# A change to a kernel

A Trainium2 kernel in Tile. Each change is traced through the code before it is run; then its result is given, and at the end why.

## The inputs

From the reference program:

~~~python
D_MODEL = 1024
BATCH = 1
SEQ = 1024
DEPTH = 1
GRID_W = 64
CTX_LEN = 256
HEAD_DIM = 64
A_HEADS = 8
A_KV_HEADS = 2
A_GROUPS = A_HEADS // A_KV_HEADS
B_HEADS = 8
B_KV_HEADS = 2
B_GROUPS = B_HEADS // B_KV_HEADS
WINDOW = 128
BLOCK = 128
ROPE_THETA = 10000.0
D_FF = 2816
CONV_WIDTH = 3
LN_EPS = 1e-5
QK_EPS = 1e-6
N_MOD = 6
DEEPNORM_ALPHA = (2.0 * DEPTH) ** 0.25
DEEPNORM_BETA = (8.0 * DEPTH) ** -0.25
OFF_QA = 0
OFF_KA = OFF_QA + A_HEADS * HEAD_DIM
OFF_VA = OFF_KA + A_KV_HEADS * HEAD_DIM
OFF_QB = OFF_VA + A_KV_HEADS * HEAD_DIM
OFF_KB = OFF_QB + B_HEADS * HEAD_DIM
OFF_VB = OFF_KB + B_KV_HEADS * HEAD_DIM
OFF_GA = OFF_VB + B_KV_HEADS * HEAD_DIM
OFF_GB = OFF_GA + D_MODEL
IN_COLS = OFF_GB + D_MODEL
kernel_name = "hybrid_window_axial_gqa_convffn_dit_layer"
_drawn_inputs = setup_inputs
def setup_inputs(seed: int = 0) -> dict:
    key = jax.random.key(seed)
    ks = jax.random.split(key, 24)
    f32 = jnp.float32
    def normal(k, shape, scale):
        return jax.random.normal(k, shape, f32) * scale
    L = DEPTH
    return {
        "x": normal(ks[0], (BATCH, SEQ, D_MODEL), 1.0),
        "c": normal(ks[1], (BATCH, D_MODEL), 1.0),
        "ctx": normal(ks[2], (BATCH, CTX_LEN, D_MODEL), 1.0),
        "c_ctx": normal(ks[3], (D_MODEL,), 1.0),
        "w_mod": normal(ks[4], (L, D_MODEL, N_MOD * D_MODEL), 0.5 * D_MODEL ** -0.5),
        "b_mod": normal(ks[5], (L, N_MOD * D_MODEL), 0.02),
        "w_in": normal(ks[6], (L, D_MODEL, IN_COLS), D_MODEL ** -0.5),
        "b_in": normal(ks[7], (L, IN_COLS), 0.02),
        "attn_sink": normal(ks[8], (L, A_HEADS), 0.5),
        "q_norm_g": 1.0 + normal(ks[9], (L, HEAD_DIM), 0.05),
        "k_norm_g": 1.0 + normal(ks[10], (L, HEAD_DIM), 0.05),
        "w_branch_a": normal(ks[11], (L, A_HEADS * HEAD_DIM, D_MODEL), (A_HEADS * HEAD_DIM) ** -0.5),
        "w_branch_b": normal(ks[12], (L, B_HEADS * HEAD_DIM, D_MODEL), (B_HEADS * HEAD_DIM) ** -0.5),
        "w_out": normal(ks[13], (L, D_MODEL, D_MODEL), DEEPNORM_BETA * D_MODEL ** -0.5),
        "ln1_g": 1.0 + normal(ks[14], (L, D_MODEL), 0.05),
        "ln1_b": normal(ks[15], (L, D_MODEL), 0.02),
        "w_up": normal(ks[16], (L, D_MODEL, 2 * D_FF), D_MODEL ** -0.5),
        "conv_w": normal(ks[17], (L, CONV_WIDTH, 2 * D_FF), CONV_WIDTH ** -0.5),
        "conv_b": normal(ks[18], (L, 2 * D_FF), 0.02),
        "w_down": normal(ks[19], (L, D_FF, D_MODEL), DEEPNORM_BETA * D_FF ** -0.5),
        "ln2_g": 1.0 + normal(ks[20], (L, D_MODEL), 0.05),
        "ln2_b": normal(ks[21], (L, D_MODEL), 0.02),
    }
def setup_inputs(seed=0):
    import zlib
    import numpy as np
    out = dict(_drawn_inputs(seed))
    spreads = {}
    factors = {'ctx': 8.0,
     'c_ctx': 4.175,
     'b_mod': 6.204,
     'b_in': 8.0,
     'attn_sink': 8.0,
     'q_norm_g': 8.0,
     'k_norm_g': 8.0,
     'w_branch_a': 3.036,
     'ln1_b': 2.857,
     'conv_b': 8.0,
     'ln2_b': 2.756}
    for name, (base, spread) in spreads.items():
        noise = np.random.default_rng([zlib.crc32(name.encode()), seed]).standard_normal(out[name].shape)
        drawn = base * np.exp(spread * noise) if base else spread * noise
        out[name] = jnp.asarray(drawn.astype(out[name].dtype))
    for name, factor in factors.items():
        out[name] = (out[name] * factor).astype(out[name].dtype)
    return out
~~~

## The kernel

This version passes the check below. Parts that the changes do not touch are left out, as marked.

~~~python
from contextlib import ExitStack
import concourse.bass as bass
import concourse.tile as tile
from concourse import mybir
from concourse._compat import with_exitstack
F32 = mybir.dt.float32
R32 = mybir.dt.float32r
AF = mybir.ActivationFunctionType
ALU = mybir.AluOpType
AX = mybir.AxisListType
P = 128
D = 1024
T = 1024
NC = 256
KT = 8
NT = 8
HD = 64
NK = T + NC
FF = 2816
NF = FF // P
GRID = 64
LN_EPS = 1e-5
QK_EPS = 1e-6
ALPHA = 2.0 ** 0.25
HALF = 512
POOL_LO = 3
LAG = 2
SPAN = 0.8
VOFF = 0.0
UHE = lambda nc, gv: nc.vector if gv else nc.gpsimd
WDL = lambda nc: nc.vector
GL = lambda nc: nc.gpsimd
VSPAN = 1.0
VSC = 0, 2
@with_exitstack
def layer_kernel(
    ctx: ExitStack,
    tc: tile.TileContext,
    xT, ctxT, c_row, cc_row, wmodT, bmod, w_kv, w_qa, w_qb, w_g, b_kv, b_qa, b_qb, b_g,
    sink, qg, kg, w_a, w_b, w_out, ln1, ln2, w_up, conv, convb, w_dn,
    rope_c, rope_s, ident_in, mask_in, out,
):
    nc = tc.nc
    PSUM = bass.MemoryType.PSUM
    def split(src, hi, lo, hi_eng, lo_eng):
        if hi_eng is nc.scalar:
            nc.scalar.copy(hi, src)
        elif hi_eng is nc.gpsimd:
            nc.gpsimd.tensor_scalar(out=hi, in0=src, scalar1=1.0, scalar2=0.0, op0=ALU.mult, op1=ALU.add)
        else:
            hi_eng.tensor_copy(hi, src)
        lo_eng.tensor_tensor(out=lo, in0=src, in1=hi.bitcast(F32), op=ALU.subtract)
    def mm3(ps, a, b, start, stop):
        nc.tensor.matmul(ps, a[0], b[0], start=start, stop=False)
        nc.tensor.matmul(ps, a[0], b[1], start=False, stop=False)
        nc.tensor.matmul(ps, a[1], b[0], start=False, stop=stop)
    const = ctx.enter_context(tc.tile_pool(name="const", bufs=1, side="left"))
    def ctile(shape, dt, name):
        return const.tile(shape, dt, tag=name, name=name)
# ... lines 60 to 62 left out
    modc = ctile([P, 48], F32, "modc")
# ... lines 64 to 71 left out
    lnx = ctile([P, 32], F32, "lnx")
    cvw = ctile([P, 2 * NF, 3], F32, "cvw")
    cvb = ctile([P, 2 * NF], F32, "cvb")
    onec = ctile([P, 1], F32, "onec")
    onesf = ctile([P, P], F32, "onesf")
    mhalf = ctile([P, 8], F32, "mhalf")
# ... lines 78 to 80 left out
    hp = tc.alloc_tile_pool(name="hp", bufs=1, side="left", reuse_waits="tile")
    def ht(name, shape=(P, T), dt=F32):
        return hp.tile(list(shape), dt, tag="H", name=name, bufs=19)
    ph1 = tc.alloc_tile_pool(name="ph1", bufs=1, side="right", reuse_waits="tile")
    ps1 = tc.alloc_tile_pool(name="ps1", bufs=8, space=PSUM, reuse_waits="tile")
    def acc_tile(name, dt=F32):
        return ps1.tile([P, 512], dt, tag="acc", name=name)
    ropec = ph1.tile([P, NT, HD], F32, tag="ropec", name="ropec")
    ropes = ph1.tile([P, NT, HD], F32, tag="ropes", name="ropes")
    gcol = ph1.tile([P, 2, HD], F32, tag="gcol", name="gcol")
    def pw(name, shape=(P, 512), dt=F32):
        return ph1.tile(list(shape), dt, tag="pw", name=name, bufs=6)
    def raw(name):
        return ph1.tile([P, 512], F32, tag="raw", name=name, bufs=3)
    def wsplit(wr, nm):
        wh = ph1.tile([P, 512], R32, tag="wp", name=f"wh{nm}", bufs=8)
        wl = ph1.tile([P, 512], R32, tag="wp", name=f"wl{nm}", bufs=8)
        split(wr, wh, wl, nc.scalar, nc.vector)
        return wh, wl
    def bias_tile(src, nm):
        b = ph1.tile([P, 512], F32, tag="bias", name=nm, bufs=2)
        nc.sync.dma_start(b, src.partition_broadcast(P))
        return b
    hTp = tc.alloc_tile_pool(name="hTp", bufs=1, side="right", reuse_waits="tile")
# ... lines 105 to 111 left out
    Q = {}
    acc = [acc_tile(f"q1acc{t}") for t in range(NT)]
    for k in range(KT):
# ... lines 115 to 126 left out
        for j in (0, 1):
            col = j * 8 + k
            junk = ph1.tile([P, D], mybir.dt.bfloat16, tag="junk", name=f"junk{j}_{k}")
# ... lines 130 to 133 left out
        nc.scalar.activation(x, x, AF.Identity, bias=modc[:, k:k + 1], scale=modc[:, 8 + k:9 + k])
        hh = hTp.tile([P, T], R32, tag="hT", name=f"hh{k}", bufs=16)
        hl = hTp.tile([P, T], R32, tag="hT", name=f"hl{k}", bufs=16)
# ... lines 137 to 162 left out
    def bc(ap, H):
        return ap.unsqueeze(1).to_broadcast([P, H, HD])
    def rope(eng, dst, src, H, cs, sn, nm, t1=None, t2=None):
        if t1 is None:
            t1, t2 = pw(f"rt1{nm}"), pw(f"rt2{nm}")
        eng.tensor_tensor(out=t1.rearrange("p (h d) -> p h d", d=HD), in0=src.rearrange("p (h d) -> p h d", d=HD),
                          in1=bc(cs, H), op=ALU.mult)
        sv = src.rearrange("p (h r a f) -> p h r a f", r=2, a=2, f=16)
        tv = t2.rearrange("p (h r a f) -> p h r a f", r=2, a=2, f=16)
        sg = sn.rearrange("p (r a f) -> p r a f", r=2, a=2)
        for a in (0, 1):
            eng.tensor_tensor(out=tv[:, :, :, a, :], in0=sv[:, :, :, 1 - a, :],
                              in1=sg[:, :, a, :].unsqueeze(1).to_broadcast([P, H, 2, 16]), op=ALU.mult)
        eng.tensor_tensor(out=dst, in0=t1, in1=t2, op=ALU.add)
    def gfold(dst, gi, t, eng):
        eng.tensor_tensor(out=dst[:, 0], in0=ropec[:, t], in1=gcol[:, gi], op=ALU.mult)
        sv = ropes[:, t].rearrange("p (r a f) -> p r a f", r=2, a=2)
        gv = gcol[:, gi].rearrange("p (r a f) -> p r a f", r=2, a=2)
        dv = dst[:, 1].rearrange("p (r a f) -> p r a f", r=2, a=2)
        for a in (0, 1):
            eng.tensor_tensor(out=dv[:, :, a, :], in0=sv[:, :, a, :], in1=gv[:, :, 1 - a, :], op=ALU.mult)
    def rms(x3, H, nm, sq=None):
        if sq is None:
            sq = pw(f"sq{nm}")
        nc.scalar.activation(sq.rearrange("p (h d) -> p h d", d=HD), x3, AF.Square)
        ss = ph1.tile([P, 8], F32, tag="ss", name=f"ss{nm}", bufs=2)[:, 0:H]
        nc.vector.tensor_reduce(out=ss, in_=sq.rearrange("p (h d) -> p h d", d=HD), axis=AX.X, op=ALU.add)
        nc.vector.tensor_scalar(out=ss, in0=ss, scalar1=1.0 / HD, scalar2=QK_EPS, op0=ALU.mult, op1=ALU.add)
        nc.gpsimd.tensor_tensor(out=ss, in0=ss, in1=mhalf[:, 0:H], op=ALU.pow)
        nc.vector.tensor_tensor(out=x3, in0=x3, in1=ss.unsqueeze(2).to_broadcast([P, H, HD]), op=ALU.mult)
    def q_evac(br, acc, bias):
        for t in range(NT):
            if t % 2 == 0:
                qq = ht(f"Q{br}_{t}", (P, 2, 512))
            q = qq[:, t % 2]
            if br == 0:
                nc.vector.scalar_tensor_tensor(out=q, in0=acc[t], scalar=0.125, in1=bias, op0=ALU.mult, op1=ALU.add)
            else:
                nc.vector.tensor_tensor(out=q, in0=acc[t], in1=bias, op=ALU.add)
            Q[br, t] = q
    def qpost(br, t):
        q = Q[br, t]
        if br == 0:
            cs, sn = ropec[:, t], ropes[:, t]
        else:
            tb = ph1.tile([P, 2, HD], F32, tag="tb", name=f"tbq{t}", bufs=2)
            gfold(tb, 0, t, nc.gpsimd)
            rms(q.rearrange("p (h d) -> p h d", d=HD), 8, f"q{t}")
            cs, sn = tb[:, 0], tb[:, 1]
        rope(nc.gpsimd if t % 3 == 2 else nc.vector, q, q, 8, cs, sn, f"q{br}_{t}")
# ... lines 213 to 225 left out
    KL = [ht(f"KL{h}", dt=R32) for h in range(4)]
    KC = ht("KC", (P, 4, NC), R32)
    VT = [ht(f"VT{t}", (P, 2, 4, P), R32) for t in range(5)]
    bias_kv = bias_tile(b_kv, "bias_kv")
    def kv_post(t, kv):
# ... lines 231 to 238 left out
        if t < NT:
            tb = ph1.tile([P, 2, HD], F32, tag="tb", name=f"tbk{t}", bufs=2)
# ... lines 241 to 256 left out
    def kv_group(tiles, nm, side):
        acc = {t: acc_tile(f"kvacc{t}") for t in tiles}
        for k in range(KT):
# ... lines 260 to 262 left out
            if NT in tiles:
                cx = ph1.tile([P, NC], F32, tag="cx", name=f"cx{k}", bufs=2)
                nc.sync.dma_start(cx, ctxT[k])
                nc.scalar.activation(cx, cx, AF.Identity, bias=modx[:, k:k + 1], scale=modx[:, 8 + k:9 + k])
                ch = ph1.tile([P, NC], R32, tag="ch", name=f"ch{k}", bufs=4)
                cl = ph1.tile([P, NC], R32, tag="ch", name=f"cl{k}", bufs=4)
# ... lines 269 to 280 left out
        for t in tiles:
            kv = ph1.tile([P, 512], F32, tag="kv", name=f"kv{t}", bufs=6)
# ... lines 283 to 292 left out
    opool = tc.alloc_tile_pool(name="opool", bufs=1, side="right", reuse_waits="tile")
    O = {}
    def otile(br, hf, hl, g):
        key = br, hf, hl, g
        if key not in O:
            O[key] = opool.tile([P, 2, HALF], R32, tag="O", name="O%d%d%d%d" % key, bufs=12)
        return O[key]
    att = tc.alloc_tile_pool(name="att", bufs=1, side="right", reuse_waits="tile")
    ps2 = tc.alloc_tile_pool(name="ps2", bufs=1, space=PSUM, reuse_waits="tile")
    npt = [0]
    maskr = att.tile([P, 2, P], R32, tag="mask", name="maskr")
    mtmp = att.tile([P, 2, P], F32, tag="ot", name="mtmp")
    nc.sync.dma_start(mtmp.rearrange("p a b -> p (a b)"), mask_in)
    nc.vector.tensor_copy(maskr, mtmp)
    def pt_tile(name, dt=F32):
        return ps2.tile([P, 512], dt, tag="pt", name=name, bufs=4)
    def s_tile(name):
        return ps2.tile([P, 512], F32, tag="s", name=name, bufs=3)
    def p_tile(name):
        return att.tile([P, 512], F32, tag="p", name=name, bufs=17)
    def small(name, shape):
        return att.tile(list(shape), F32, tag=name.split("_")[0], name=name,
                        bufs=3 if name[:2] in ("nm", "sm") else 2)
    class Unit:
        def __init__(self, br, i, g):
            self.br, self.i, self.g = br, i, g
            self.nm = f"{br}_{i}_{g}"
            if br == 1:
                self.chunks = [(0, 512), (512, 512)]
                self.kt = list(range(10))
            else:
                w = [j for j in (i - 1, i, i + 1) if 0 <= j < NT]
                self.chunks = [(w[0] * P, len(w) * P)]
                self.kt = w + [8, 9]
            self.nc_ = len(self.chunks) + 1
            self.pc = {}
        def qprep(self):
            nm = self.nm
            q3 = Q[self.br, self.i][:, self.g * 256:(self.g + 1) * 256].rearrange("p (h d) -> p h d", d=HD)
            qs = att.tile([P, 4, P], R32, tag="qs", name=f"qs{nm}", bufs=1)
            split(q3, qs[:, :, 0:HD], qs[:, :, HD:P], nc.gpsimd, nc.gpsimd)
            tr = pt_tile(f"qtr{nm}", R32)
            for h in range(4):
                nc.tensor.transpose(tr[:, h * P:(h + 1) * P], qs[:, h], identr)
            q1 = att.tile([P, 512], R32, tag="q1", name=f"q1{nm}", bufs=2)
            q2 = att.tile([P, 512], R32, tag="q2", name=f"q2{nm}", bufs=2)
            nc.scalar.copy(q1, tr)
            nc.vector.tensor_copy(q2[0:HD], q1[HD:P])
            nc.vector.tensor_copy(q2[HD:P], q1[0:HD])
            self.q = q1, q2
        def qk(self, o, h, ks, stop=True):
            hs = slice(h * P, (h + 1) * P)
            nc.tensor.matmul(o, self.q[0][:, hs], ks, start=True, stop=False)
            nc.tensor.matmul(o, self.q[1][:, hs], ks, start=False, stop=stop)
        def begin(self):
            self.nmx = small(f"nmx_{self.nm}", (P, 4, 3))
            self.sm = small(f"sm_{self.nm}", (P, 4, 3))
        def soft(self, s, p, h, c, W):
            nc.scalar.activation(p, s, AF.Exp, bias=self.nmx[:, h, c:c + 1], accum_out=self.sm[:, h, c:c + 1])
        def lat(self, h, c):
            k0, w = self.chunks[c]
# ... lines 354 to 370 left out
        def cxp(self, pr):
            kh = self.br * 2 + self.g
            c = self.nc_ - 1
            s = s_tile(f"s{self.nm}_x{pr}")
            for a in range(2):
                self.qk(s[:, a * NC:(a + 1) * NC], pr * 2 + a, KC[:, kh])
            nc.vector.reduce_max(self.nmx[:, pr * 2:pr * 2 + 2, c], s.rearrange("p (a b) -> p a b", a=2), axis=AX.X,
                                 negate=True)
            p = p_tile(f"p{self.nm}_x{pr}")
            for a in range(2):
                self.soft(s[:, a * NC:(a + 1) * NC], p[:, a * NC:(a + 1) * NC], pr * 2 + a, c, NC)
                self.pc[pr * 2 + a, c] = p[:, a * NC:(a + 1) * NC]
        def norm(self):
            C = self.nc_
# ... lines 385 to 409 left out
        def score_steps(self):
            steps = [self.begin]
            for pr in range(2):
                for h in (pr * 2, pr * 2 + 1):
                    for c in range(self.nc_ - 1):
                        steps.append(lambda h=h, c=c: self.lat(h, c))
                steps.append(lambda pr=pr: self.cxp(pr))
            steps.append(self.norm)
            return steps
        def pslice(self, h, n):
            if n >= len(self.kt) - 2:
                m = n - len(self.kt) + 2
                return self.pc[h, self.nc_ - 1][:, m * P:(m + 1) * P]
            return self.pc[h, n // 4][:, (n % 4) * P:(n % 4 + 1) * P]
        def value_steps(self):
# ... lines 425 to 428 left out
            def tr_step(n):
# ... lines 430 to 432 left out
                hi = att.tile([P, 512], R32, tag="pth", name=f"pth{nm}_{n}", bufs=4)
                lo = att.tile([P, 512], R32, tag="ptl", name=f"ptl{nm}_{n}", bufs=4)
                npt[0] += 1
                if self.br and npt[0] % POOL_LO == 0:
                    rw = att.tile([P, 512], F32, tag="ptr", name=f"prw{nm}_{n}", bufs=2)
# ... lines 438 to 443 left out
            def av_step(n):
                if n == 0:
                    self.av = ps2.tile([P, 512], F32, tag="av", name=f"av{nm}")
                hi, lo = parts.pop(n)
                v = VT[kt[n] // 2][:, kt[n] % 2, vh]
                nc.tensor.matmul(self.av, v, hi, start=n == 0, stop=False)
                nc.tensor.matmul(self.av, v, lo, start=False, stop=n == last)
            def out_step():
                av = self.av
                up = att.tile([HD, 512], F32, tag="up", name=f"up{nm}", bufs=1)
                nc.scalar.copy(up, av[HD:P])
                ot = att.tile([P, 2, P], F32, tag="ot", name=f"ot{nm}", bufs=1)
                for h in range(2):
                    nc.vector.tensor_tensor(out=ot[h * HD:(h + 1) * HD],
                                            in0=av[0:HD].rearrange("p (a b q) -> p a b q", b=2, q=P)[:, :, h],
                                            in1=up.rearrange("p (a b q) -> p a b q", b=2, q=P)[:, :, h], op=ALU.add)
                hf = self.i // 4
                qs = slice((self.i % 4) * P, (self.i % 4 + 1) * P)
                split(ot, otile(self.br, hf, 0, self.g)[:, :, qs], otile(self.br, hf, 1, self.g)[:, :, qs],
                      nc.gpsimd, nc.gpsimd)
            steps = []
            for n in range(last + 1 + LAG):
                def f(n=n):
                    if n <= last:
                        tr_step(n)
                    if n >= LAG:
                        av_step(n - LAG)
                    if n == last + LAG:
                        out_step()
                steps.append(f)
            return steps
    bT = {}
    def branch_steps(br, wsrc, halves, wpool):
        steps = []
        w = {}
        def ld(f2, key):
            r = wpool.tile([P, 8, P], F32, tag="wraw", name=f"rwb{br}_{key}", bufs=1)
            nc.sync.dma_start(r, wsrc[f2])
            h = wpool.tile([P, 8, P], R32, tag="whl", name=f"hwb{br}_{key}", bufs=2)
            l = wpool.tile([P, 8, P], R32, tag="whl", name=f"lwb{br}_{key}", bufs=2)
            split(r, h, l, nc.gpsimd, nc.gpsimd)
            w[f2] = h, l
        def grp(f, hf, mk):
            if (br, f) not in bT:
                bT[br, f] = ht(f"bT{br}_{f}")
            wh, wl = w[f // 2]
            ps = mk(f"b{br}_{f}_{hf}")
            for j in range(4):
                k = (f % 2) * 4 + j
                a = O[br, hf, 0, j // 2][:, j % 2], O[br, hf, 1, j // 2][:, j % 2]
                mm3(ps, (wh[:, k], wl[:, k]), a, j == 0, j == 3)
            nc.scalar.copy(bT[br, f][:, hf * HALF:(hf + 1) * HALF], ps)
        for f2 in range(4):
            steps.append(lambda f2=f2: ld(f2, f"{f2}_{halves[0]}"))
            for f in (2 * f2, 2 * f2 + 1):
                for hf in halves:
                    steps.append(lambda f=f, hf=hf: grp(f, hf, pt_tile))
        return steps
    units = [Unit(br, i, g) for br in (0, 1) for i in range(NT) for g in range(2)]
    units[0].qprep()
    units[1].qprep()
    fill = []
    nu = len(units)
    vq = []
    for u in range(nu + 1):
        vs = []
        while vq and (vq[0] <= u - 2 or vq[0] >= 16 or u >= 17):
            vs += units[vq.pop(0)].value_steps()
        ss = []
        if u < nu:
            ss = units[u].score_steps()
            if u + 2 < nu:
                ss.append(units[u + 2].qprep)
        if u == 18:
            fill += branch_steps(0, w_a, (0, 1), att)
        if u == 26:
            fill += branch_steps(1, w_b, (0,), att)
        nf = 0
        if u >= 18:
            left = (26 if u < 26 else 33) - u
            nf = -(-len(fill) // left)
        fs = [fill.pop(0) for _ in range(nf)]
        tot = max(len(vs), len(ss), 1)
        seq = []
        for lst, of, sp in ((ss, 0.0, SPAN), (vs, VOFF, VSPAN), (fs, 0.0, 1.0)):
            for n, st_ in enumerate(lst):
                seq.append((of + sp * (n + 0.5) / len(lst), st_))
        for _, st_ in sorted(seq, key=lambda e: e[0]):
            st_()
        if u < nu:
            vq.append(u)
    for st_ in branch_steps(1, w_b, (1,), att):
        st_()
    ps2.release()
    att.release()
    post = tc.alloc_tile_pool(name="post", bufs=1, side="left", reuse_waits="tile")
    ps3 = tc.alloc_tile_pool(name="ps3", bufs=1, space=PSUM, reuse_waits="tile")
    opool.release()
    za = tc.alloc_tile_pool(name="za", bufs=1, side="right", reuse_waits="tile")
    def ta(name, dt=F32):
        return za.tile([P, T], dt, tag="A", name=name, bufs=8)
    def tz(name, dt=F32):
        return za.tile([P, T], dt, tag="Z", name=name, bufs=8)
    def tm(name, dt=F32, w=T):
        return post.tile([P, w], dt, tag="m", name=name, bufs=4)
    def big(name):
        return ps3.tile([P, T], F32, tag="big", name=name, bufs=3)
    def sml(name, w=512):
        return ps3.tile([P, w], F32, tag="sml", name=name, bufs=2)
    def weight(src, nm, n, tag="w", he=None, le=None, bufs=4, rtag="raw", rbufs=2):
        r = post.tile([P, n, P], F32, tag=rtag, name=f"r{nm}", bufs=rbufs)
        nc.sync.dma_start(r, src)
        h = post.tile([P, n, P], R32, tag=tag, name=f"h{nm}", bufs=bufs)
        l = post.tile([P, n, P], R32, tag=tag, name=f"l{nm}", bufs=bufs)
        split(r, h, l, he or nc.gpsimd, le or nc.gpsimd)
        return h, l
    def hsl(hf):
        return slice(hf * HALF, (hf + 1) * HALF)
    def gemm(ps, w, a, n, halves=(0, 1), hook=None):
        for k in range(n):
            for hf in halves:
                s = hsl(hf)
                mm3(ps[:, s], (w[0][:, k], w[1][:, k]), (a[k][0][:, s], a[k][1][:, s]), k == 0, k == n - 1)
                if hook:
                    hook()
    hg = []
    for k in range(KT):
        x = tm(f"xg{k}")
        nc.sync.dma_start(x, xT[k])
        nc.scalar.activation(x, x, AF.Identity, bias=modc[:, k:k + 1], scale=modc[:, 8 + k:9 + k])
        mk = tz if k < 4 else ta
        h, l = mk(f"gh{k}", R32), mk(f"gl{k}", R32)
        split(x, h, l, nc.vector, nc.vector)
        hg.append((h, l))
    csb = tm("csb")
    nc.sync.dma_start(csb, c_row.partition_broadcast(P))
    nc.scalar.activation(csb, csb, AF.Silu)
    late = list(range(16, 48))
    def mods(n):
        for _ in range(min(n, len(late))):
            col = late.pop(0)
            w = tm(f"wml{col}")
            nc.sync.dma_start(w, wmodT[col])
            nc.vector.tensor_tensor_reduce(out=w, in0=w, in1=csb, scale=1.0, scalar=bmc[:, col:col + 1],
                                           op0=ALU.mult, op1=ALU.add, accum_out=modc[:, col:col + 1])
    mrg = []
    for f in range(KT):
        for br in (0, 1):
            w = weight(w_g[br * 8 + f], f"wg{br}_{f}", 8)
            ps = big(f"g{br}_{f}")
            gemm(ps, w, hg, 8)
            sg = tm(f"sg{br}_{f}")
            nc.scalar.activation(sg, ps, AF.Sigmoid, bias=bgc[:, br * 8 + f:br * 8 + f + 1])
            nc.vector.tensor_tensor(out=bT[br, f], in0=bT[br, f], in1=sg, op=ALU.mult)
        m = bT[0, f]
        nc.vector.tensor_tensor(out=m, in0=m, in1=bT[1, f], op=ALU.add)
        mh, ml = ht(f"mh{f}", dt=R32), ht(f"ml{f}", dt=R32)
        split(m, mh, ml, nc.vector, nc.vector)
        mrg.append((mh, ml))
        mods(4)
    nc.vector.tensor_scalar(out=modc[:, 32:40], in0=modc[:, 32:40], scalar1=1.0, scalar2=None, op0=ALU.add)
    nc.vector.tensor_tensor(out=lnx[:, 0:8], in0=ln1c[:, 0:8], in1=modc[:, 32:40], op=ALU.mult)
    nc.vector.tensor_tensor(out=lnx[:, 8:16], in0=ln1c[:, 8:16], in1=modc[:, 32:40], op=ALU.mult)
    nc.vector.tensor_tensor(out=lnx[:, 8:16], in0=lnx[:, 8:16], in1=modc[:, 24:32], op=ALU.add)
    nc.vector.tensor_scalar(out=lnx[:, 16:32], in0=ln1c, scalar1=ALPHA, scalar2=None, op0=ALU.mult)
    def tiny(name):
        return post.tile([P, 8], F32, tag="tiny", name=name, bufs=6)
    def bcast_row(cols, n, nm):
        dg = post.tile([P, 4, P], F32, tag="dg", name=f"dg{nm}", bufs=1)
        nc.vector.tensor_tensor(out=dg[:, 0:n], in0=ident.unsqueeze(1).to_broadcast([P, n, P]),
                                in1=cols.unsqueeze(2).to_broadcast([P, n, P]), op=ALU.mult)
        ps = sml(f"bc{nm}")
        nc.tensor.matmul(ps[:, 0:n * P], onesf, dg[:, 0:n].rearrange("p a b -> p (a b)"), start=True, stop=True)
        return ps[:, 0:n * P]
    def ln_add(zf, zs, zq, s, first, nm, qe, se):
        w = s.stop - s.start
        if first:
            nc.scalar.activation(zq[:, s], zf[:, s], AF.Square)
            nc.gpsimd.tensor_scalar(out=zs[:, s], in0=zf[:, s], scalar1=1.0, scalar2=0.0, op0=ALU.mult, op1=ALU.add)
            return
        q = tm(f"sq{nm}", w=w)
        nc.scalar.activation(q, zf[:, s], AF.Square)
        se.tensor_tensor(out=zs[:, s], in0=zs[:, s], in1=zf[:, s], op=ALU.add)
        qe.tensor_tensor(out=zq[:, s], in0=zq[:, s], in1=q, op=ALU.add)
    def layer_norm(z, zs, zq, s, nm, emit):
        w = s.stop - s.start
        n = w // P
        st = sml(f"st{nm}")
        for t in range(n):
            ts = slice(s.start + t * P, s.start + (t + 1) * P)
            nc.tensor.matmul(st[:, t:t + 1], zs[:, ts], onec, start=True, stop=True)
            nc.tensor.matmul(st[:, n + t:n + t + 1], zq[:, ts], onec, start=True, stop=True)
        mv, m2, rs, mr = (tiny(f"{a}{nm}") for a in ("mv", "m2", "rs", "mr"))
        nc.vector.tensor_scalar(out=mv[:, 0:2 * n], in0=st[:, 0:2 * n], scalar1=1.0 / D, scalar2=None, op0=ALU.mult)
        nc.vector.tensor_tensor(out=m2[:, 0:n], in0=mv[:, 0:n], in1=mv[:, 0:n], op=ALU.mult)
        nc.vector.scalar_tensor_tensor(out=rs[:, 0:n], in0=mv[:, n:2 * n], scalar=LN_EPS, in1=m2[:, 0:n], op0=ALU.add,
                                       op1=ALU.subtract)
        nc.gpsimd.tensor_tensor(out=rs[:, 0:n], in0=rs[:, 0:n], in1=mhalf[:, 0:n], op=ALU.pow)
        nc.vector.tensor_tensor(out=mr[:, 0:n], in0=mv[:, 0:n], in1=rs[:, 0:n], op=ALU.mult)
        rsb = bcast_row(rs[:, 0:n], n, f"r{nm}")
        mrp = bcast_row(mr[:, 0:n], n, f"m{nm}")
        mrs = post.tile([P, HALF], F32, tag="mrs", name=f"mrs{nm}")[:, 0:w]
        nc.scalar.copy(mrs, mrp)
        for f in range(KT):
            zf = z[f][:, s]
            nc.vector.tensor_tensor(out=zf, in0=zf, in1=rsb, op=ALU.mult)
            if f % 2:
                nc.gpsimd.tensor_tensor(out=zf, in0=zf, in1=mrs, op=ALU.subtract)
            else:
                nc.vector.tensor_tensor(out=zf, in0=zf, in1=mrp, op=ALU.subtract)
            emit(f, s)
    z = [None] * KT
    zs, zq = tm("zs1"), tm("zq1")
    full = slice(0, T)
    pss, axs, wts = {}, {}, {}
    def wout_start(f):
        wts[f] = weight(w_out[f], f"wo{f}", 8, tag="w" if f < 6 else "wd")
        z[f] = tz(f"z{f}")
        nc.sync.dma_start(z[f], xT[f])
        nc.gpsimd.tensor_scalar(out=z[f], in0=z[f], scalar1=ALPHA, scalar2=0.0, op0=ALU.mult, op1=ALU.add)
        pss[f] = big(f"y{f}")
    def wout_z(f, s):
        nc.vector.scalar_tensor_tensor(out=z[f][:, s], in0=pss[f][:, s], scalar=modc[:, 16 + f:17 + f],
                                       in1=z[f][:, s], op0=ALU.mult, op1=ALU.add)
        late_ = f >= 5
        ln_add(z[f], zs, zq, s, f == 0, f"a{f}_{s.start}", nc.vector if late_ else nc.gpsimd, nc.gpsimd)
    for f in range(5):
        wout_start(f)
        gemm(pss[f], wts[f], mrg, 8)
        wout_z(f, full)
    for f in (5, 6, 7):
        wout_start(f)
    h2n = []
    def emit1(f, s):
        hf = s.start // HALF
        if hf == 0:
            h2n.append((ht(f"h2h{f}", dt=R32), ht(f"h2l{f}", dt=R32)))
        t = tm(f"h2t{f}_{hf}", w=HALF)
        nc.scalar.activation(t, z[f][:, s], AF.Identity, bias=lnx[:, 8 + f:9 + f], scale=lnx[:, f:f + 1])
        split(t, h2n[f][0][:, s], h2n[f][1][:, s], nc.vector, nc.vector if f % 2 else nc.gpsimd)
        if f % 2:
            nc.gpsimd.tensor_scalar(out=z[f][:, s], in0=z[f][:, s], scalar1=lnx[:, 16 + f:17 + f],
                                    scalar2=lnx[:, 24 + f:25 + f], op0=ALU.mult, op1=ALU.add)
        else:
            nc.scalar.activation(z[f][:, s], z[f][:, s], AF.Identity, bias=lnx[:, 24 + f:25 + f],
                                 scale=lnx[:, 16 + f:17 + f])
    for hf in (0, 1):
        for f in (5, 6, 7):
            gemm(pss[f], wts[f], mrg, 8, halves=(hf,))
            wout_z(f, hsl(hf))
        layer_norm(z, zs, zq, hsl(hf), f"a{hf}", emit1)
    gts, wdn = {}, {}
    pend = []
    cnt = [0]
    def hook():
        cnt[0] += 1
        if pend and cnt[0] % 4 == 0:
            pend.pop(0)()
    def up(j, first):
        cv, pw_ = [], []
        for gv in (0, 1):
            w = weight(w_up[2 * j + gv], f"wu{gv}_{j}", 8, he=UHE(nc, gv), le=nc.vector if gv else nc.gpsimd)
            pw_.append((big(f"u{gv}_{j}"), w))
        if first:
            for hf in (0, 1):
                for gv in (0, 1):
                    gemm(pw_[gv][0], pw_[gv][1], h2n, 8, halves=(hf,))
        for gv in (0, 1):
            ps, w = pw_[gv]
            if not first:
                gemm(ps, w, h2n, 8, hook=hook)
            c = gv * NF + j
            t = tm(f"t{gv}_{j}")
            nc.scalar.activation(t, ps, AF.Identity, bias=cvb[:, c:c + 1], scale=cvw[:, c, 1:2])
            nc.vector.scalar_tensor_tensor(out=t[:, 1:T], in0=ps[:, 0:T - 1], scalar=cvw[:, c, 0:1], in1=t[:, 1:T],
                                           op0=ALU.mult, op1=ALU.add)
            nc.vector.scalar_tensor_tensor(out=t[:, 0:T - 1], in0=ps[:, 1:T], scalar=cvw[:, c, 2:3],
                                           in1=t[:, 0:T - 1], op0=ALU.mult, op1=ALU.add)
            cv.append(t)
        nc.scalar.activation(cv[0], cv[0], AF.Silu)
        nc.vector.tensor_tensor(out=cv[0], in0=cv[0], in1=cv[1], op=ALU.mult)
        gh, gl = ta(f"gth{j}", R32), ta(f"gtl{j}", R32)
        split(cv[0], gh, gl, nc.scalar, GL(nc))
        gts[j] = (gh, gl)
    def wd_load(j, tag):
        wdn[j] = weight(w_dn[j], f"wd{j}", 8, tag=tag, he=nc.scalar, le=WDL(nc), rtag="rawd", rbufs=1)
    def y_mm(ps, f, js, s, start, stop):
        for n, j in enumerate(js):
            mm3(ps, (wdn[j][0][:, f], wdn[j][1][:, f]), (gts[j][0][:, s], gts[j][1][:, s]), start and n == 0,
                stop and n == len(js) - 1)
    def accum(f, s, ps):
        nc.vector.scalar_tensor_tensor(out=z[f][:, s], in0=ps, scalar=modc[:, 40 + f:41 + f], in1=z[f][:, s],
                                       op0=ALU.mult, op1=ALU.add)
    def chunk(f, hf, js):
        ps = sml(f"y{js[0]}_{f}_{hf}")
        y_mm(ps, f, js, hsl(hf), True, True)
        accum(f, hsl(hf), ps)
    for j in range(NF):
        up(j, j == 0)
        if j % 2 == 1:
            while pend:
                pend.pop(0)()
            if j < NF - 4:
                for jj in (j - 1, j):
                    wd_load(jj, "wd")
                cnt[0] = -8
                pend += [lambda f=f, hf=hf, js=[j - 1, j]: chunk(f, hf, js) for f in range(KT) for hf in (0, 1)]
    for n, j in enumerate(range(NF - 4, NF)):
        wd_load(j, "wd" if n < 2 else "w")
    zs2, zq2 = tm("zs2"), tm("zq2")
    def emit2(f, s):
        w = s.stop - s.start
        t = tm(f"of{f}_{s.start}", w=w)
        nc.scalar.activation(t, z[f][:, s], AF.Identity, bias=ln2c[:, 8 + f:9 + f], scale=ln2c[:, f:f + 1])
        nc.sync.dma_start(out[f][:, s], t)
    js = list(range(NF - 4, NF))
    for si, s in enumerate((slice(0, 512), slice(512, 768), slice(768, 1024))):
        w = s.stop - s.start
        for f in range(0, KT, 2):
            ps = big(f"yl{f}_{s.start}")
            for a in (0, 1):
                y_mm(ps[:, a * 512:a * 512 + w], f + a, js, s, True, True)
                accum(f + a, s, ps[:, a * 512:a * 512 + w])
                ln_add(z[f + a], zs2, zq2, s, f + a == 0, f"b{f + a}_{s.start}", nc.vector, nc.gpsimd)
        layer_norm(z, zs2, zq2, s, f"b{si}", emit2)
    ps3.release()
    za.release()
    post.release()
    hp.release()
def _arrange(i):
    import numpy as np
    def A(a):
        return np.ascontiguousarray(a)
# ... lines 777 to 780 left out
    b_in = np.asarray(i["b_in"])[0]
    w_up = np.asarray(i["w_up"])[0]
    w_dn = np.asarray(i["w_down"])[0]
    qa = np.arange(0, 512)
    qb = np.arange(768, 1280)
    kv = np.concatenate([np.arange(512, 640), np.arange(1280, 1408), np.arange(640, 768), np.arange(1408, 1536)])
    def col(v):
        return np.asarray(v).reshape(-1, P).T
    def tiles(w):
        k, n = w.shape
        return w.reshape(k // P, P, n // P, P).transpose(2, 1, 0, 3)
    def pair(w):
        t = tiles(w)
        return t.reshape(4, 2, P, 4, P).transpose(0, 2, 1, 3, 4).reshape(4, P, 8, P)
    up = tiles(w_up)
    up = np.stack([up[:NF], up[NF:]], 1).reshape(2 * NF, P, 8, P)
# ... lines 797 to 806 left out
    big = np.float32(-(2.0 ** 100))
# ... lines 808 to 818 left out
        w_g=A(tiles(w_in[:, 1536:])),
# ... lines 820 to 826 left out
        w_a=A(pair(np.asarray(i["w_branch_a"])[0])),
        w_b=A(pair(np.asarray(i["w_branch_b"])[0])),
        w_out=A(tiles(np.asarray(i["w_out"])[0])),
        ln1=A(np.concatenate([col(np.asarray(i["ln1_g"])[0]), col(np.asarray(i["ln1_b"])[0])], 1)),
        ln2=A(np.concatenate([col(np.asarray(i["ln2_g"])[0]), col(np.asarray(i["ln2_b"])[0])], 1)),
        w_up=A(up),
        conv=A(cw.reshape(3, 2 * NF, P).transpose(2, 1, 0)),
        convb=A(col(np.asarray(i["conv_b"])[0])),
        w_dn=A(dn),
# ... lines 836 to 841 left out
def kernel(**inputs):
# ... lines 843 to 849 left out
    for name, a in _arrange(inputs).items():
        arrays[f"in_{name}_dram"] = a
        args[name] = nc.dram_tensor(f"in_{name}_dram", a.shape, _mybir.dt.from_np(a.dtype), kind="ExternalInput").ap()
    out = nc.dram_tensor("out_0_dram", (KT, P, T), _mybir.dt.float32, kind="ExternalOutput").ap()
# ... lines 854 to 859 left out
~~~

## The check

Each version is built for the chip and then run in the instruction-level simulator with its race detector on. The run must end, and the outputs must be finite and agree with the reference within bounds. A version can fail by a data race, a semaphore race, a deadlock, NaN or inf, wrong values, a read of memory that it has not written, or a refusal by the build. The simulator fills memory that was never written with NaN and refuses most reads of bytes that still belong to an earlier tile. Tile gives a tile its slot at its first write; tiles of one tag take their slots in the order in which the code first writes them, while other ready work may be reordered; a deadlock over slots is found when the kernel is built.

## Change 1, to the kernel above

~~~diff
--- before.py
+++ after.py
@@ -26,10 +26,17 @@
 POOL_LO = 3
 LAG = 2
 SPAN = 0.8
+SPLIT_F = 4
+LN1_D = 3500.0, 4500.0, 1500.0, 500.0
+LN2_D = 2500.0, 5000.0, 1500.0, 700.0
+LN2_S = slice(0, 512), slice(512, 768), slice(768, 1024)
+YD = 5000.0, 2200.0
+LN1_S = slice(0, 512), slice(512, 768), slice(768, 1024)
 VOFF = 0.0
-UHE = lambda nc, gv: nc.vector if gv else nc.gpsimd
-WDL = lambda nc: nc.vector
-GL = lambda nc: nc.gpsimd
+UHE = "scalar", "scalar"
+ULE = "gpsimd", "vector"
+WDL = "vector"
+GL = "vector"
 VSPAN = 1.0
 VSC = 0, 2
 @with_exitstack
@@ -337,8 +344,8 @@
             q1 = att.tile([P, 512], R32, tag="q1", name=f"q1{nm}", bufs=2)
             q2 = att.tile([P, 512], R32, tag="q2", name=f"q2{nm}", bufs=2)
             nc.scalar.copy(q1, tr)
-            nc.vector.tensor_copy(q2[0:HD], q1[HD:P])
-            nc.vector.tensor_copy(q2[HD:P], q1[0:HD])
+            nc.sync.dma_start(q2[0:HD].bitcast(F32), q1[HD:P].bitcast(F32))
+            nc.sync.dma_start(q2[HD:P].bitcast(F32), q1[0:HD].bitcast(F32))
             self.q = q1, q2
         def qk(self, o, h, ks, stop=True):
             hs = slice(h * P, (h + 1) * P)
@@ -473,7 +480,7 @@
                 steps.append(f)
             return steps
     bT = {}
-    def branch_steps(br, wsrc, halves, wpool):
+    def branch_steps(br, wsrc, halves, wpool, engs):
         steps = []
         w = {}
         def ld(f2, key):
@@ -481,7 +488,7 @@
             nc.sync.dma_start(r, wsrc[f2])
             h = wpool.tile([P, 8, P], R32, tag="whl", name=f"hwb{br}_{key}", bufs=2)
             l = wpool.tile([P, 8, P], R32, tag="whl", name=f"lwb{br}_{key}", bufs=2)
-            split(r, h, l, nc.gpsimd, nc.gpsimd)
+            split(r, h, l, *engs)
             w[f2] = h, l
         def grp(f, hf, mk):
             if (br, f) not in bT:
@@ -515,9 +522,9 @@
             if u + 2 < nu:
                 ss.append(units[u + 2].qprep)
         if u == 18:
-            fill += branch_steps(0, w_a, (0, 1), att)
+            fill += branch_steps(0, w_a, (0, 1), att, (nc.gpsimd, nc.gpsimd))
         if u == 26:
-            fill += branch_steps(1, w_b, (0,), att)
+            fill += branch_steps(1, w_b, (0,), att, (nc.gpsimd, nc.gpsimd))
         nf = 0
         if u >= 18:
             left = (26 if u < 26 else 33) - u
@@ -532,7 +539,7 @@
             st_()
         if u < nu:
             vq.append(u)
-    for st_ in branch_steps(1, w_b, (1,), att):
+    for st_ in branch_steps(1, w_b, (1,), att, (nc.scalar, nc.vector)):
         st_()
     ps2.release()
     att.release()
@@ -588,10 +595,16 @@
                                            op0=ALU.mult, op1=ALU.add, accum_out=modc[:, col:col + 1])
     mrg = []
     for f in range(KT):
-        for br in (0, 1):
-            w = weight(w_g[br * 8 + f], f"wg{br}_{f}", 8)
-            ps = big(f"g{br}_{f}")
-            gemm(ps, w, hg, 8)
+        gw = [(weight(w_g[br * 8 + f], f"wg{br}_{f}", 8), big(f"g{br}_{f}")) for br in (0, 1)]
+        if f == 0:
+            for k in range(KT):
+                for w, ps in gw:
+                    for hf in (0, 1):
+                        mm3(ps[:, hsl(hf)], (w[0][:, k], w[1][:, k]), (hg[k][0][:, hsl(hf)], hg[k][1][:, hsl(hf)]),
+                            k == 0, k == KT - 1)
+        for br, (w, ps) in enumerate(gw):
+            if f:
+                gemm(ps, w, hg, 8)
             sg = tm(f"sg{br}_{f}")
             nc.scalar.activation(sg, ps, AF.Sigmoid, bias=bgc[:, br * 8 + f:br * 8 + f + 1])
             nc.vector.tensor_tensor(out=bT[br, f], in0=bT[br, f], in1=sg, op=ALU.mult)
@@ -609,14 +622,19 @@
     def tiny(name):
         return post.tile([P, 8], F32, tag="tiny", name=name, bufs=6)
     def bcast_row(cols, n, nm):
-        dg = post.tile([P, 4, P], F32, tag="dg", name=f"dg{nm}", bufs=1)
+        dg = tm(f"dg{nm}", w=HALF).rearrange("p (a b) -> p a b", b=P)
         nc.vector.tensor_tensor(out=dg[:, 0:n], in0=ident.unsqueeze(1).to_broadcast([P, n, P]),
                                 in1=cols.unsqueeze(2).to_broadcast([P, n, P]), op=ALU.mult)
         ps = sml(f"bc{nm}")
         nc.tensor.matmul(ps[:, 0:n * P], onesf, dg[:, 0:n].rearrange("p a b -> p (a b)"), start=True, stop=True)
         return ps[:, 0:n * P]
+    sqs = []
+    def ln_flush():
+        while sqs:
+            sqs.pop(0)()
     def ln_add(zf, zs, zq, s, first, nm, qe, se):
         w = s.stop - s.start
+        ln_flush()
         if first:
             nc.scalar.activation(zq[:, s], zf[:, s], AF.Square)
             nc.gpsimd.tensor_scalar(out=zs[:, s], in0=zf[:, s], scalar1=1.0, scalar2=0.0, op0=ALU.mult, op1=ALU.add)
@@ -624,94 +642,116 @@
         q = tm(f"sq{nm}", w=w)
         nc.scalar.activation(q, zf[:, s], AF.Square)
         se.tensor_tensor(out=zs[:, s], in0=zs[:, s], in1=zf[:, s], op=ALU.add)
-        qe.tensor_tensor(out=zq[:, s], in0=zq[:, s], in1=q, op=ALU.add)
-    def layer_norm(z, zs, zq, s, nm, emit):
+        sqs.append(lambda: qe.tensor_tensor(out=zq[:, s], in0=zq[:, s], in1=q, op=ALU.add))
+    pend = []
+    clock = [0.0]
+    def tick(n):
+        clock[0] += n
+        while pend and clock[0] >= pend[0][0]:
+            d, fn = pend.pop(0)
+            clock[0] -= d
+            fn()
+        if not pend:
+            clock[0] = 0.0
+    def drain(keep=0):
+        while len(pend) > keep:
+            pend.pop(0)[1]()
+            clock[0] = 0.0
+    def ln_steps(z, zs, zq, s, nm, emit, first, gap, gap2, each):
         w = s.stop - s.start
         n = w // P
-        st = sml(f"st{nm}")
-        for t in range(n):
-            ts = slice(s.start + t * P, s.start + (t + 1) * P)
-            nc.tensor.matmul(st[:, t:t + 1], zs[:, ts], onec, start=True, stop=True)
-            nc.tensor.matmul(st[:, n + t:n + t + 1], zq[:, ts], onec, start=True, stop=True)
         mv, m2, rs, mr = (tiny(f"{a}{nm}") for a in ("mv", "m2", "rs", "mr"))
-        nc.vector.tensor_scalar(out=mv[:, 0:2 * n], in0=st[:, 0:2 * n], scalar1=1.0 / D, scalar2=None, op0=ALU.mult)
-        nc.vector.tensor_tensor(out=m2[:, 0:n], in0=mv[:, 0:n], in1=mv[:, 0:n], op=ALU.mult)
-        nc.vector.scalar_tensor_tensor(out=rs[:, 0:n], in0=mv[:, n:2 * n], scalar=LN_EPS, in1=m2[:, 0:n], op0=ALU.add,
-                                       op1=ALU.subtract)
-        nc.gpsimd.tensor_tensor(out=rs[:, 0:n], in0=rs[:, 0:n], in1=mhalf[:, 0:n], op=ALU.pow)
-        nc.vector.tensor_tensor(out=mr[:, 0:n], in0=mv[:, 0:n], in1=rs[:, 0:n], op=ALU.mult)
-        rsb = bcast_row(rs[:, 0:n], n, f"r{nm}")
-        mrp = bcast_row(mr[:, 0:n], n, f"m{nm}")
-        mrs = post.tile([P, HALF], F32, tag="mrs", name=f"mrs{nm}")[:, 0:w]
-        nc.scalar.copy(mrs, mrp)
-        for f in range(KT):
+        bcs = []
+        def stats():
+            ln_flush()
+            st = sml(f"st{nm}")
+            for t in range(n):
+                ts = slice(s.start + t * P, s.start + (t + 1) * P)
+                nc.tensor.matmul(st[:, t:t + 1], zs[:, ts], onec, start=True, stop=True)
+                nc.tensor.matmul(st[:, n + t:n + t + 1], zq[:, ts], onec, start=True, stop=True)
+            nc.vector.tensor_scalar(out=mv[:, 0:2 * n], in0=st[:, 0:2 * n], scalar1=1.0 / D, scalar2=None,
+                                    op0=ALU.mult)
+            nc.vector.tensor_tensor(out=m2[:, 0:n], in0=mv[:, 0:n], in1=mv[:, 0:n], op=ALU.mult)
+            nc.vector.scalar_tensor_tensor(out=rs[:, 0:n], in0=mv[:, n:2 * n], scalar=LN_EPS, in1=m2[:, 0:n],
+                                           op0=ALU.add, op1=ALU.subtract)
+            nc.gpsimd.tensor_tensor(out=rs[:, 0:n], in0=rs[:, 0:n], in1=mhalf[:, 0:n], op=ALU.pow)
+            nc.vector.tensor_tensor(out=mr[:, 0:n], in0=mv[:, 0:n], in1=rs[:, 0:n], op=ALU.mult)
+        def cast():
+            for a, c in (("r", rs), ("m", mr)):
+                o = post.tile([P, HALF], F32, tag="mrs", name=f"{a}b{nm}", bufs=2)[:, 0:w]
+                nc.scalar.copy(o, bcast_row(c[:, 0:n], n, f"{a}{nm}"))
+                bcs.append(o)
+        def apply(f):
             zf = z[f][:, s]
-            nc.vector.tensor_tensor(out=zf, in0=zf, in1=rsb, op=ALU.mult)
-            if f % 2:
-                nc.gpsimd.tensor_tensor(out=zf, in0=zf, in1=mrs, op=ALU.subtract)
-            else:
-                nc.vector.tensor_tensor(out=zf, in0=zf, in1=mrp, op=ALU.subtract)
+            nc.vector.tensor_tensor(out=zf, in0=zf, in1=bcs[0], op=ALU.mult)
+            e = nc.gpsimd if f % 2 else nc.vector
+            e.tensor_tensor(out=zf, in0=zf, in1=bcs[1], op=ALU.subtract)
             emit(f, s)
+        return [(first, stats), (gap, cast)] + [(gap2 if f == 0 else each, lambda f=f: apply(f)) for f in range(KT)]
     z = [None] * KT
     zs, zq = tm("zs1"), tm("zq1")
     full = slice(0, T)
-    pss, axs, wts = {}, {}, {}
+    wts = {}
     def wout_start(f):
-        wts[f] = weight(w_out[f], f"wo{f}", 8, tag="w" if f < 6 else "wd")
+        wts[f] = weight(w_out[f], f"wo{f}", 8, tag="w" if f < SPLIT_F + 2 else "wd", he=nc.scalar, le=nc.vector)
         z[f] = tz(f"z{f}")
         nc.sync.dma_start(z[f], xT[f])
         nc.gpsimd.tensor_scalar(out=z[f], in0=z[f], scalar1=ALPHA, scalar2=0.0, op0=ALU.mult, op1=ALU.add)
-        pss[f] = big(f"y{f}")
-    def wout_z(f, s):
-        nc.vector.scalar_tensor_tensor(out=z[f][:, s], in0=pss[f][:, s], scalar=modc[:, 16 + f:17 + f],
-                                       in1=z[f][:, s], op0=ALU.mult, op1=ALU.add)
-        late_ = f >= 5
-        ln_add(z[f], zs, zq, s, f == 0, f"a{f}_{s.start}", nc.vector if late_ else nc.gpsimd, nc.gpsimd)
-    for f in range(5):
+    def wout_z(f, s, ps):
+        nc.vector.scalar_tensor_tensor(out=z[f][:, s], in0=ps, scalar=modc[:, 16 + f:17 + f], in1=z[f][:, s],
+                                       op0=ALU.mult, op1=ALU.add)
+        ln_add(z[f], zs, zq, s, f == 0, f"a{f}_{s.start}", nc.vector if f >= SPLIT_F else nc.gpsimd, nc.gpsimd)
+    for f in range(SPLIT_F):
         wout_start(f)
-        gemm(pss[f], wts[f], mrg, 8)
-        wout_z(f, full)
-    for f in (5, 6, 7):
+        ps = big(f"y{f}")
+        gemm(ps, wts[f], mrg, 8)
+        wout_z(f, full, ps)
+    for f in range(SPLIT_F, KT):
         wout_start(f)
     h2n = []
     def emit1(f, s):
-        hf = s.start // HALF
-        if hf == 0:
+        w = s.stop - s.start
+        if s.start == 0:
             h2n.append((ht(f"h2h{f}", dt=R32), ht(f"h2l{f}", dt=R32)))
-        t = tm(f"h2t{f}_{hf}", w=HALF)
+        t = tm(f"h2t{f}_{s.start}", w=w)
         nc.scalar.activation(t, z[f][:, s], AF.Identity, bias=lnx[:, 8 + f:9 + f], scale=lnx[:, f:f + 1])
         split(t, h2n[f][0][:, s], h2n[f][1][:, s], nc.vector, nc.vector if f % 2 else nc.gpsimd)
+    def mm_ticked(o, w, a, s, n=KT):
+        for k in range(n):
+            mm3(o, (w[0][:, k], w[1][:, k]), (a[k][0][:, s], a[k][1][:, s]), k == 0, k == n - 1)
+            tick((s.stop - s.start) / 0.8)
+    for si, s in enumerate(LN1_S):
+        w = s.stop - s.start
+        for f in range(SPLIT_F, KT, 2):
+            ps = big(f"y{f}_{si}")
+            for a in (0, 1):
+                mm_ticked(ps[:, a * HALF:a * HALF + w], wts[f + a], mrg, s)
+            for a in (0, 1):
+                wout_z(f + a, s, ps[:, a * HALF:a * HALF + w])
+        pend += ln_steps(z, zs, zq, s, f"a{si}", emit1, *LN1_D)
+    gts, wdn, ups = {}, {}, {}
+    def up_start(j, gv, tag="w"):
+        if (j, gv) not in ups:
+            w = weight(w_up[2 * j + gv], f"wu{gv}_{j}", 8, tag=tag, he=getattr(nc, UHE[gv]), le=getattr(nc, ULE[gv]))
+            ups[j, gv] = big(f"u{gv}_{j}"), w, set()
+        return ups[j, gv]
+    def up_mm(j, gv, slices):
+        ps, w, done = up_start(j, gv)
+        for s in slices:
+            if s.start not in done:
+                mm_ticked(ps[:, s], w, h2n, s)
+                done.add(s.start)
+    def zscale(f):
         if f % 2:
-            nc.gpsimd.tensor_scalar(out=z[f][:, s], in0=z[f][:, s], scalar1=lnx[:, 16 + f:17 + f],
+            nc.gpsimd.tensor_scalar(out=z[f], in0=z[f], scalar1=lnx[:, 16 + f:17 + f],
                                     scalar2=lnx[:, 24 + f:25 + f], op0=ALU.mult, op1=ALU.add)
         else:
-            nc.scalar.activation(z[f][:, s], z[f][:, s], AF.Identity, bias=lnx[:, 24 + f:25 + f],
-                                 scale=lnx[:, 16 + f:17 + f])
-    for hf in (0, 1):
-        for f in (5, 6, 7):
-            gemm(pss[f], wts[f], mrg, 8, halves=(hf,))
-            wout_z(f, hsl(hf))
-        layer_norm(z, zs, zq, hsl(hf), f"a{hf}", emit1)
-    gts, wdn = {}, {}
-    pend = []
-    cnt = [0]
-    def hook():
-        cnt[0] += 1
-        if pend and cnt[0] % 4 == 0:
-            pend.pop(0)()
-    def up(j, first):
-        cv, pw_ = [], []
+            nc.scalar.activation(z[f], z[f], AF.Identity, bias=lnx[:, 24 + f:25 + f], scale=lnx[:, 16 + f:17 + f])
+    def up_conv(j):
+        cv = []
         for gv in (0, 1):
-            w = weight(w_up[2 * j + gv], f"wu{gv}_{j}", 8, he=UHE(nc, gv), le=nc.vector if gv else nc.gpsimd)
-            pw_.append((big(f"u{gv}_{j}"), w))
-        if first:
-            for hf in (0, 1):
-                for gv in (0, 1):
-                    gemm(pw_[gv][0], pw_[gv][1], h2n, 8, halves=(hf,))
-        for gv in (0, 1):
-            ps, w = pw_[gv]
-            if not first:
-                gemm(ps, w, h2n, 8, hook=hook)
+            up_mm(j, gv, [slice(0, HALF), slice(HALF, T)])
+            ps = ups.pop((j, gv))[0]
             c = gv * NF + j
             t = tm(f"t{gv}_{j}")
             nc.scalar.activation(t, ps, AF.Identity, bias=cvb[:, c:c + 1], scale=cvw[:, c, 1:2])
@@ -723,10 +763,10 @@
         nc.scalar.activation(cv[0], cv[0], AF.Silu)
         nc.vector.tensor_tensor(out=cv[0], in0=cv[0], in1=cv[1], op=ALU.mult)
         gh, gl = ta(f"gth{j}", R32), ta(f"gtl{j}", R32)
-        split(cv[0], gh, gl, nc.scalar, GL(nc))
+        split(cv[0], gh, gl, nc.scalar, getattr(nc, GL))
         gts[j] = (gh, gl)
     def wd_load(j, tag):
-        wdn[j] = weight(w_dn[j], f"wd{j}", 8, tag=tag, he=nc.scalar, le=WDL(nc), rtag="rawd", rbufs=1)
+        wdn[j] = weight(w_dn[j], f"wd{j}", 8, tag=tag, he=nc.scalar, le=getattr(nc, WDL), rtag="rawd", rbufs=1)
     def y_mm(ps, f, js, s, start, stop):
         for n, j in enumerate(js):
             mm3(ps, (wdn[j][0][:, f], wdn[j][1][:, f]), (gts[j][0][:, s], gts[j][1][:, s]), start and n == 0,
@@ -738,35 +778,50 @@
         ps = sml(f"y{js[0]}_{f}_{hf}")
         y_mm(ps, f, js, hsl(hf), True, True)
         accum(f, hsl(hf), ps)
-    for j in range(NF):
-        up(j, j == 0)
+    for j, gv in ((0, 0), (0, 1), (1, 0)):
+        up_start(j, gv, "wd" if j else "w")
+    for si, s in enumerate(LN1_S):
+        drain((len(LN1_S) - 1 - si) * (KT + 2))
+        for j, gv in ((0, 0), (0, 1), (1, 0)):
+            up_mm(j, gv, [s])
+            if s.stop == T:
+                ups[j, gv][2].add(HALF)
+    up_conv(0)
+    for f in range(KT):
+        zscale(f)
+    for j in range(1, NF):
+        up_conv(j)
         if j % 2 == 1:
-            while pend:
-                pend.pop(0)()
+            drain()
             if j < NF - 4:
                 for jj in (j - 1, j):
                     wd_load(jj, "wd")
-                cnt[0] = -8
-                pend += [lambda f=f, hf=hf, js=[j - 1, j]: chunk(f, hf, js) for f in range(KT) for hf in (0, 1)]
+                pend += [(YD[1] if f or hf else YD[0], lambda f=f, hf=hf, js=[j - 1, j]: chunk(f, hf, js))
+                         for f in range(KT) for hf in (0, 1)]
     for n, j in enumerate(range(NF - 4, NF)):
         wd_load(j, "wd" if n < 2 else "w")
     zs2, zq2 = tm("zs2"), tm("zq2")
     def emit2(f, s):
         w = s.stop - s.start
-        t = tm(f"of{f}_{s.start}", w=w)
+        t = ht(f"of{f}_{s.start}", (P, w))
         nc.scalar.activation(t, z[f][:, s], AF.Identity, bias=ln2c[:, 8 + f:9 + f], scale=ln2c[:, f:f + 1])
         nc.sync.dma_start(out[f][:, s], t)
     js = list(range(NF - 4, NF))
-    for si, s in enumerate((slice(0, 512), slice(512, 768), slice(768, 1024))):
+    ps3.release()
+    ps4 = tc.alloc_tile_pool(name="ps4", bufs=1, space=PSUM, reuse_waits="tile")
+    def sml(name, w=512):
+        return ps4.tile([P, w], F32, tag="sml", name=name, bufs=8)
+    for si, s in enumerate(LN2_S):
         w = s.stop - s.start
-        for f in range(0, KT, 2):
-            ps = big(f"yl{f}_{s.start}")
-            for a in (0, 1):
-                y_mm(ps[:, a * 512:a * 512 + w], f + a, js, s, True, True)
-                accum(f + a, s, ps[:, a * 512:a * 512 + w])
-                ln_add(z[f + a], zs2, zq2, s, f + a == 0, f"b{f + a}_{s.start}", nc.vector, nc.gpsimd)
-        layer_norm(z, zs2, zq2, s, f"b{si}", emit2)
-    ps3.release()
+        for f in range(KT):
+            o = sml(f"yl{f}_{s.start}")[:, 0:w]
+            y_mm(o, f, js, s, True, True)
+            accum(f, s, o)
+            ln_add(z[f], zs2, zq2, s, f == 0, f"b{f}_{s.start}", nc.vector, nc.gpsimd)
+            tick(len(js) * w / 0.8)
+        pend += ln_steps(z, zs2, zq2, s, f"b{si}", emit2, *LN2_D)
+    drain()
+    ps4.release()
     za.release()
     post.release()
     hp.release()
~~~

### Trace

1. Hunks in order.
- Constants: new delays and slice tuples; engine choices become strings.
- qprep: q2 is filled by two `nc.sync.dma_start` calls instead of VectorE copies (tags q1, q2, bufs 2).
- `branch_steps`: takes the split engines; the last call uses scalar and vector.
- Gates: both weights and both `big` tiles are made first; for f == 0 the order is k outermost.
- `bcast_row`: dg moves from its own tag to "m".
- `ln_add`: the zq add is deferred in `sqs`.
- `layer_norm` becomes `ln_steps`, run from `pend` by `tick`; mrs goes to bufs 2.
- w_out: four rows whole, four in three slices.
- Up: `ups` dict and done-sets; z scaling moves to `zscale`.
- Tail: of tiles go to tag H, ps3 is replaced by ps4 with 8 sml banks.

2. q2. The operands are `q2[0:HD].bitcast(F32)` and `q1[HD:P].bitcast(F32)`, each [64, 512]. Both sides are F32, so no cast occurs; the Trainium skill's DMA page confines casts to GpSimd, and a float32r destination would count as one. q1 was written through R32 by `nc.scalar.copy(q1, tr)`, so the bits moved are already rounded. The halves are disjoint, both are SBUF, and Tile orders the matmul after both. Whether the builder objects to an R32 matmul operand produced through an F32 view cannot be seen here; a small risk stays.

3. Engines. `getattr(nc, "scalar")` names the object `split` compares with `nc.scalar`. The splits read and write SBUF only. In `apply`, GpSimd reads `bcs[1]`, an SBUF tile, never PSUM. All legal.

4. Gates. Tag w has 4 slots; two weights take 4. Tag big has 3 slots; two are used. For f=1 the first new weight needs the release of br 0 of f=0, whose matmuls stand earlier in the code. In the k-outer order the four groups (2 tiles x 2 halves) lie in four different banks, so no start flag clears another open group's bits.

5. Tag m, 4 slots, in w_out. zs1 and zq1 hold two; csb ends after the last `mods(4)`. A pending sq holds one. The next `ln_add` calls `ln_flush()` before its own `tm`, so the add is emitted before the next sq. Between sq a7_768 and the flush in stats of slice 2 lie cast and eight applies of slice 1; each dg or h2t is consumed by instructions emitted beside it, so one free slot serves them in turn.

6. Ticks. A 512-wide slice ticks 640 per k, 5120 per call; a 256-wide one 320 per k, 2560 per call, 10240 for four. During slice 1: stats at 3500, cast at 8000, apply 0 at 9500, apply 1 at 10000. Slice 2 starts near 240: applies 2 to 7 by about 3000, slice-1 stats near 6500, its cast at 11000, not reached by 10480. `drain(20)` then finds 19 entries, all belonging to slices 1 and 2, so h2n has 8 pairs before the first `up_mm`. `drain(10)` and `drain(0)` guarantee that slices 1 and 2 are complete before their reads. No h2n bytes are read before being written.

7. Does tag H deadlock? mrg holds 16 of 19 slots, h2h0, h2l0 and h2h1 take three, and h2l1 waits for a mrg tile. mrg ends with slice 2's matmuls for f=7. These need big tiles: y4_0, y6_0, y4_1 take slots 0, 1, 2; y6_1 takes 0, y4_2 takes 1, y6_2 takes 2 after y4_1. y4_1 is released by `wout_z` for f=4 and 5 on slice 1, emitted at 5120, before apply 1. So the last matmuls do not depend on h2l1.

8. Slice-1 stats stand on the PE before some f=6 and f=7 matmuls, and their zq adds stand on VectorE after blocked applies. Would that close the cycle? The m order is h2t1_0, sq a6_512, sq a7_512, h2t2_0. With zs, zq and h2t1 held, the fourth slot serves sq a6 and then sq a7. Their adds need no H slot. The scheduler takes ready work past a split that waits for its slot, and likewise takes ready mrg matmuls past stats. No dependency runs from mrg matmuls to h2l1, so there is no true cycle, though this is the tightest place.

9. mrs, sml, tiny. Cast of slice 1 needs both mrs slots, released by the last apply of slice 0, emitted earlier. Its two sml tiles wait for the copies; the next st comes later in the code. tiny: four tiles per norm, six slots; mv and m2 end in stats, rs and mr in cast, before the next norm's later tiles are needed. Closed.

10. Up PSUM. (0,0), (0,1), (1,0) take the three big slots. Columns 512:768 and 768:1024 share a bank, but the first group is complete when the second's start comes; that start clears bits, not data, by the PSUM page. The done-sets hold 0, 512, 768, so `up_conv` skips both halves for these. (1,1) takes a big slot released by `up_conv(0)`. `t` tiles in m come after the last stats flushed zs1 and zq1.

11. Weights. w: wo4 and wo5 are done before wu(0,0) and wu(0,1). wd: wo6 and wo7 fill four, then wu(1,0) takes two, then wd0 and wd1 follow `up_conv(1)`. Every later pair follows `drain()`. For j=21, wd 18 and 19 go to wd, 20 and 21 to w: four slots each. Tag A: gts 0..3 make 8 tiles, drained at j=3; at the end 18..21 make 8.

12. z values. `emit1` reads z unscaled and `zscale` runs after all applies and before the first chunk. The formula with lnx[16:32] is unchanged. `y_mm` covers j = 0..17 in pairs and 18..21 last.

13. Tail. `pend` is empty at j=21, so ps3 is released with nothing still to be emitted on it. The second `def sml` rebinds the name that `bcast_row` and stats look up, so they take ps4, 8 x 2 KiB banks. The of tiles take H slots that h2n frees after the last up matmul. m holds zs2, zq2, sq and dg: four. The final `drain()` emits the last norm; its stats flush the last add.

14. Space. dg's removed 2 KiB pays for the second mrs of 2 KiB; post does not grow.

15. Weighing. The parts of _arrange, kernel and lat left out do not decide anything found. The riskiest new access is the interleaved write of h2n in H while mrg is live, closed by the `wout_z` emitted before apply 1 and by mrg matmuls depending on no H slot; next is the F32 view on q2. No fault is found; the forecast is a pass.

Verdict before the run: it passes the check (chance of passing: 80 in 100).

### Result

The version passed the check.

## Why change 1 passed

A near version read memory that it had not written, or went out of bounds:

~~~text
RuntimeError: Attempt to read data for sbuf tensor h2h6_10020 (id: 1714) accessed memory that's potentially conflicting with
  - mh4_8944 (line 90, id: 1590)
~~~

From that version to this one (the hunks that bear on the fault; 11 others are left out):

~~~diff
--- before.py
+++ after.py
@@ -28,6 +28,6 @@
 SPAN = 0.8
 SPLIT_F = 4
-LN1_D = 3500.0, 2500.0, 1000.0
-LN2_D = 3500.0, 2500.0, 1000.0
+LN1_D = 3500.0, 4500.0, 1500.0, 500.0
+LN2_D = 2500.0, 5000.0, 1500.0, 700.0
 LN2_S = slice(0, 512), slice(512, 768), slice(768, 1024)
 YD = 5000.0, 2200.0
@@ -643,9 +654,9 @@
         if not pend:
             clock[0] = 0.0
-    def drain():
-        while pend:
+    def drain(keep=0):
+        while len(pend) > keep:
             pend.pop(0)[1]()
-        clock[0] = 0.0
-    def ln_steps(z, zs, zq, s, nm, emit, first, gap, each):
+            clock[0] = 0.0
+    def ln_steps(z, zs, zq, s, nm, emit, first, gap, gap2, each):
         w = s.stop - s.start
         n = w // P
@@ -676,5 +688,5 @@
             e.tensor_tensor(out=zf, in0=zf, in1=bcs[1], op=ALU.subtract)
             emit(f, s)
-        return [(first, stats), (gap, cast)] + [(gap if f == 0 else each, lambda f=f: apply(f)) for f in range(KT)]
+        return [(first, stats), (gap, cast)] + [(gap2 if f == 0 else each, lambda f=f: apply(f)) for f in range(KT)]
     z = [None] * KT
     zs, zq = tm("zs1"), tm("zq1")
@@ -769,12 +781,11 @@
     for j, gv in ((0, 0), (0, 1), (1, 0)):
         up_start(j, gv, "wd" if j else "w")
-    for s in (slice(0, HALF),) + LN1_S[1:]:
+    for si, s in enumerate(LN1_S):
+        drain((len(LN1_S) - 1 - si) * (KT + 2))
         for j, gv in ((0, 0), (0, 1), (1, 0)):
             up_mm(j, gv, [s])
             if s.stop == T:
                 ups[j, gv][2].add(HALF)
-                if gv or j:
-                    drain()
-                    up_conv(j) if j == 0 else None
+    up_conv(0)
     for f in range(KT):
         zscale(f)
~~~

The easiest break is `up_mm` reading `h2n` columns before `apply` has written them. What guarantees it is `drain((len(LN1_S) - 1 - si) * (KT + 2))`, with values 20, 10 and 0, run before each slice's matmuls, though here the new delays alone already bring every step out before its read. It forces every norm step of that slice out first, whatever the clock says.

In this loop the near version drained only inside `if s.stop == T:`, under `if gv or j:` and after that pass's `up_mm`, so in the last slice (0, 0) and (0, 1) relied on ticks, as did all reads of the first two slices. Its delays were 3500, 2500 and 1000. Counting ticks from the start of the second w_out slice:
- two w_out slices give 20480;
- three 512-wide up calls give 15360;
- three 256-wide calls give 7680, so the last slice begins at 43520.

Each norm costs 3500 + 2500 + 2500 + 7 × 1000 = 15500. The third norm's apply 6 is therefore due at 31000 + 14500 = 45500. The read at k = 6 is emitted at 43520 + 6 × 320 = 45440, 60 too early, while apply 5 (44500) is already out.

The message names `h2h6` over bytes of `mh4`: columns 768:1024 of that slot had not been written by `h2h6`. The tick count is derived from the code, and the tile in the message agrees with it. Rule, from the code: Tile orders a read only after writes already emitted.

The trace in hindsight. The forecast was right. Step 6 decided it. Recounted with the new delays, the second w_out slice ends with 240 on the clock, 19 entries remain before `drain(20)`, and `drain(10)` and `drain(0)` cover the other two slices. Step 15 ranks the H slots while `mrg` lives as the riskiest access. The near run points instead at the emission order that step 6 closed. Step 8 rested partly on the scheduler taking ready work past a blocked split. The pass settles that for this build, along with step 2's doubt whether the builder accepts `q2` written through an F32 view. Neither is a statement about the chip.

To carry over. When producer steps are queued on an emission-time clock, sum the delays against the ticks up to the last slice's last k, and look for an unconditional drain before the first consumer of each slice.
